# A change to a kernel

A Trainium2 kernel in Tile. Each change is traced through the code before it is run; then its result is given, and at the end why.

## The inputs

From the reference program:

~~~python
D_MODEL = 1024
BATCH = 1
SEQ = 512
DEPTH = 1
N_META = 16
CHUNK = 64
N_PAD = CHUNK - N_META
GLA_HEADS = 4
GLA_DK = 128
GLA_DV = 256
GLA_KEY = GLA_HEADS * GLA_DK
GLA_VAL = GLA_HEADS * GLA_DV
GATE_RANK = 16
GATE_TAU = 16.0
SSM_WIDTH = D_MODEL
SSM_GROUP = 16
SSM_GROUPS = SSM_WIDTH // SSM_GROUP
SSM_STATE = 64
D_FF = 4 * D_MODEL
EPS = 1e-6
Q_END = GLA_KEY
K_END = Q_END + GLA_KEY
V_END = K_END + GLA_VAL
R_END = V_END + GLA_VAL
A_END = R_END + GATE_RANK
U_END = A_END + SSM_WIDTH
G1_END = U_END + D_MODEL
IN_WIDTH = G1_END + D_MODEL
N_HEADS = 8
QK_NOPE_DIM = 64
QK_ROPE_DIM = 32
V_HEAD_DIM = 64
Q_LORA_RANK = 384
KV_LORA_RANK = 256
ROPE_BASE = 10000.0
Q_BLOCK = 128
QK_DIM = QK_NOPE_DIM + QK_ROPE_DIM
ATTN_WIDTH = N_HEADS * V_HEAD_DIM
CONV_CHANNELS = 512
CONV_KERNEL = 31
N_GROUPS = 4
EXPERTS_PER_GROUP = 8
TOP_K_IN_GROUP = 2
D_EXPERT = 128
IN_COLS = Q_LORA_RANK + KV_LORA_RANK + QK_ROPE_DIM + 2 * CONV_CHANNELS + 2 * D_MODEL
def setup_inputs(seed=0):
    out = dict(first_inputs(seed))
    for name, value in second_inputs(seed + 1).items():
        if name != "x":
            out[name + "_2"] = value
    return out
def setup_inputs(seed=0):
    import zlib
    import numpy as np
    out = dict(_drawn_inputs(seed))
    spreads = {}
    factors = {'a_re': 8.0,
     'b_re': 3.301,
     'b_im': 3.365,
     'c_re': 3.314,
     'c_im': 3.359,
     'b_glu': 4.515,
     'ada_b_2': 5.447,
     'norm1_g_2': 8.0,
     'norm2_g_2': 8.0,
     'q_norm_g_2': 8.0,
     'w_uq_2': 4.716,
     'kv_norm_g_2': 8.0,
     'conv_b_2': 8.0,
     'conv_ln_g_2': 8.0,
     'conv_ln_b_2': 8.0,
     'router_group_b_2': 8.0,
     'router_expert_b_2': 8.0,
     'final_norm_g_2': 2.754}
    for name, (base, spread) in spreads.items():
        noise = np.random.default_rng([zlib.crc32(name.encode()), seed]).standard_normal(out[name].shape)
        drawn = base * np.exp(spread * noise) if base else spread * noise
        out[name] = __import__('jax').numpy.asarray(drawn.astype(out[name].dtype))
    for name, factor in factors.items():
        out[name] = (out[name] * factor).astype(out[name].dtype)
    return out
~~~

## The kernel

This version passes the check below. Parts that the changes do not touch are left out, as marked.

~~~python
import itertools
import math
from contextlib import ExitStack, contextmanager
import numpy as np
import concourse.bass as bass
import concourse.tile as tile
from concourse import mybir
from concourse._compat import with_exitstack
F32 = mybir.dt.float32
F32R = mybir.dt.float32r
I32 = mybir.dt.int32
BF16 = mybir.dt.bfloat16
AF = mybir.ActivationFunctionType
OP = mybir.AluOpType
PSUM = bass.MemoryType.PSUM
DRAM = bass.MemoryType.DRAM
SEQ = 512
DM = 1024
# ... lines 19 to 24 left out
SPREAD = 14
# ... lines 26 to 44 left out
def helpers(e):
# ... lines 46 to 48 left out
    def wload(src, n):
        raw = e.wp.tile([128, 2048], F32, name="raw", tag="raw", bufs=e.raw_bufs)
        e.last_load = nc.sync.dma_start(raw[:, :n], src)
        return raw
    def wsplit(src, k, c, sub=nc.vector):
        n = k * c
        raw = wload(src.rearrange("p k c -> p (k c)"), n)
        hi = e.wp.tile([128, 2048], F32R, name="whi", tag="whi", bufs=e.w_bufs)
# ... lines 57 to 60 left out
    def wsplit_to(src, hi, lo, n, sub=nc.vector):
        raw = wload(src.rearrange("p k c -> p (k c)"), n)
# ... lines 63 to 66 left out
    def row_bc(pool, src, name, bufs=1):
        t = pool.tile([128, DM], F32, name=name, tag="row", bufs=bufs)
# ... lines 69 to 71 left out
    def mm3(out, a, b, ks, asl, bsl, first=True, last=True):
# ... lines 73 to 95 left out
        return h, nc.vector.scalar_tensor_tensor(lo, src, scale, hi.bitcast(F32), op0=OP.mult, op1=OP.subtract)
# ... lines 97 to 99 left out
        nc.scalar.activation(y, sumsq, AF.Sqrt, scale=inv_n, bias=e.eps[:p])
# ... lines 101 to 115 left out
    V = nc.vector
# ... lines 117 to 119 left out
    def T(name):
        if name not in tmp:
            tmp[name] = sp.tile([128, 32], F32, name="q_" + name, bufs=1)
        return tmp[name]
# ... lines 124 to 126 left out
        V.tensor_scalar(k, x, 1.4426950408889634, MAGIC, op0=OP.mult, op1=OP.add)
# ... lines 128 to 132 left out
        V.tensor_scalar(p, r, cs[7], None, op0=OP.mult)
# ... lines 134 to 136 left out
        V.tensor_scalar(z, k, 127.0, 8388608.0, op0=OP.add, op1=OP.mult)
        V.tensor_copy(ki, z)
        V.scalar_tensor_tensor(out, p, 1.0, ki.bitcast(F32), op0=OP.add, op1=OP.mult)
# ... lines 140 to 156 left out
    V.scalar_tensor_tensor(s, s, 1.0, r, op0=OP.add, op1=OP.mult)
# ... lines 158 to 162 left out
    V.tensor_scalar(c, c, 1.0, None, op0=OP.add)
# ... lines 164 to 167 left out
    V.tensor_scalar(h, m, 2.0, None, op0=OP.is_ge)
# ... lines 169 to 239 left out
    V = nc.vector
# ... lines 241 to 288 left out
    V = nc.vector
# ... lines 290 to 321 left out
def ssm_load(e, sp, ei):
# ... lines 323 to 325 left out
    T = sp.tile([128, 4, 2, 128], F32, name="Tb", bufs=1)
# ... lines 327 to 331 left out
def ssm_main(e, sp, ei, CL, U, T):
# ... lines 333 to 340 left out
    for q in range(4):
        o = y[:, q * 128:(q + 1) * 128]
        for g2 in range(2):
            nc.tensor.matmul(y[64 * g2:64 * g2 + 64, q * 128:(q + 1) * 128],
                             lhsT=U[:, g2, q, 2:66], rhs=T[:, q, g2, :], start=True, stop=False,
                             skip_group_check=True)
# ... lines 347 to 375 left out
def normed(e, pool, x, g_row, sh_row=None, rsqrt=None):
    nc = e.nc
    rs = row_rms(e, pool, [x], 128, 1.0 / DM, rsqrt)
    xs = pool.tile([128, DM], F32, name="nxs", tag="nxs", bufs=2)
    nc.vector.scalar_tensor_tensor(xs, x, rs, g_row, op0=OP.mult, op1=OP.mult)
# ... lines 381 to 421 left out
def behind(e, last):
    with ExitStack() as s:
        for i in last:
            s.enter_context(e.tc.issue_after(i.ins))
        yield
# ... lines 427 to 439 left out
def gate_weights(e, pool):
    nc = e.nc
    raw = pool.tile([128, 8, 32], F32, name="war", bufs=1)
# ... lines 443 to 452 left out
    V = nc.vector
# ... lines 454 to 469 left out
    nc.scalar.activation(az, az, AF.Exp, scale=-1.0)
# ... lines 471 to 476 left out
    V = nc.vector
# ... lines 478 to 498 left out
        nc.scalar.activation(q, p, AF.Copy, scale=128.0 ** -0.5)
# ... lines 500 to 508 left out
        nc.scalar.activation(th, p, AF.Tanh, scale=0.5)
# ... lines 510 to 513 left out
def gla_chain(e, pool, h, bp, parts):
    nc = e.nc
    V = nc.vector
# ... lines 517 to 532 left out
    nc.scalar.activation(E1, d1f, AF.Exp, scale=s)
    nc.scalar.activation(E2, d1f, AF.Exp, scale=-s)
# ... lines 535 to 546 left out
    nc.scalar.activation(E4, d4, AF.Exp, scale=-s)
    V.tensor_mul(E4, E4, k)
    nc.scalar.activation(E3, br, AF.Exp, scale=s)
# ... lines 550 to 596 left out
    rs = e.rsqrt(pool, ss, 1.0 / 256, 4)
# ... lines 598 to 626 left out
    V = nc.vector
# ... lines 628 to 656 left out
def load_gs(e, ghi, glo):
    nc = e.nc
    V = nc.vector
    for t in range(4):
        raw = e.wload(e.gs_dram[t * 128:(t + 1) * 128], DM)
# ... lines 662 to 673 left out
    V = nc.vector
# ... lines 675 to 678 left out
        nc.scalar.activation(tb, pb, AF.Tanh, scale=0.5, bias=e.hb[:, 8 + mm:9 + mm])
        V.tensor_scalar(tb, tb, 0.5, 0.5, op0=OP.mult, op1=OP.add)
# ... lines 681 to 706 left out
def mixer_out(e, pool):
    nc, A = e.nc, e.A
    V = nc.vector
# ... lines 710 to 716 left out
    def rows(t, ps2):
        rs = row_rms(e, pool, ps2, 128, 1.0 / DM, e.rsqrt_act)
        y = pool.tile([128, DM], F32, name="my", bufs=1)
        for half, p in enumerate(ps2):
            s = slice(half * 512, half * 512 + 512)
            V.scalar_tensor_tensor(y[:, s], p, rs, g1[:, s], op0=OP.mult, op1=OP.mult)
            V.tensor_add(e.h1[:, t, s], e.h1[:, t, s], y[:, s])
        return normed(e, pool, e.h1[:, t], g2, rsqrt=e.rsqrt_act)
# ... lines 725 to 732 left out
    w0 = split_unit(e, e.mb2, A["w_ff1"][0], nc.gpsimd)
# ... lines 734 to 746 left out
def ada_part(e, pool, i):
    nc, A = e.nc, e.A
    V = nc.vector
    acc = pool.tile([128, DM], F32, name="aacc", bufs=1)
    for k in range(8):
        raw = pool.tile([128, DM], F32, name="araw", bufs=2)
# ... lines 753 to 758 left out
    for half in range(2):
        s = slice(half * 512, half * 512 + 512)
        d = slice(i * DM + half * 512, i * DM + half * 512 + 512)
        row = pool.tile([1, 2, 512], F32, name="arow", bufs=1)
# ... lines 763 to 770 left out
    V = nc.vector
# ... lines 772 to 814 left out
def ffn_end(e, pool):
    nc, A = e.nc, e.A
    V = nc.vector
# ... lines 818 to 823 left out
    def done(t, half):
# ... lines 825 to 828 left out
    def rows(t, n=1):
        sq = pool.tile([128, 2, 2], F32, name="fsq", bufs=2)
        V.tensor_add(sq[:, 0, :n], ss[:, t:t + n, 0], ss[:, t:t + n, 1])
        rs = e.rsqrt_act(pool, sq[:, 0, :n], 1.0 / DM, n)
        for i in range(n):
            x1 = e.h1[:, t + i]
            V.scalar_tensor_tensor(x1, acc[:, t + i], rs[:, i:i + 1], x1, op0=OP.mult, op1=OP.add)
            jk = pool.tile([128, DM], BF16, name="njk", tag="njk", bufs=1)
            nc.scalar.activation(jk, x1, AF.Square, accum_out=sq[:, 1, i:i + 1])
            nc.sync.dma_start(e.x1_dram[(t + i) * 128:(t + i + 1) * 128], x1)
        rs = e.rsqrt_act(pool, sq[:, 1, :n], 1.0 / DM, n)
        out = []
        for i in range(n):
            xs = pool.tile([128, DM], F32, name="nxs", tag="nxs", bufs=2)
            V.scalar_tensor_tensor(xs, e.h1[:, t + i], rs[:, i:i + 1], m1, op0=OP.mult, op1=OP.mult)
            for h in range(2):
                (V if t != 2 and h else nc.gpsimd).tensor_add(xs[:, H[h]], xs[:, H[h]], sh1[:, H[h]])
            out.append(xs)
        return out
# ... lines 848 to 900 left out
    V = nc.vector
# ... lines 902 to 932 left out
    V.scalar_tensor_tensor(s, s, 1.0, r, op0=OP.add, op1=OP.mult)
# ... lines 934 to 938 left out
    V.tensor_scalar(c, c, 1.0, None, op0=OP.add)
# ... lines 940 to 942 left out
    V.tensor_scalar(h, m, 2.0, None, op0=OP.is_ge)
    V.scalar_tensor_tensor(b, h, -2.0, m, op0=OP.mult, op1=OP.add)
    V.tensor_scalar(h, h, -2.0, 1.0, op0=OP.mult, op1=OP.add)
def conv_in(e, pool, m, between):
    nc, A = e.nc, e.A
    V = nc.vector
    with behind(e, () if m else e.turned):
        w = e.wsplit(A["w_cv"][m], 8, 256)
    (pb, _, _), = proj_f(e, w, 1, e.h2, [(0, SEQ)])
    tb = pool.tile([128, 512], F32, name="ctb", bufs=2)
    nc.scalar.activation(tb, pb, AF.Tanh, scale=0.5)
    if m == 3:
        between()
    (pa, _, _), = proj_f(e, w, 0, e.h2, [(0, SEQ)])
# ... lines 957 to 963 left out
def conv_tap(e, m, k, eng=None, tmp=None):
    nc = e.nc
    y = e.cy[:, m]
    src = e.cu[:, m, k:k + SEQ]
    w = e.cw[:, m * 31 + k:m * 31 + k + 1]
    if k == 0:
        nc.scalar.activation(y, src, AF.Identity, scale=w, bias=vec(e, "conv_b_2", m))
    elif eng is None:
        nc.vector.scalar_tensor_tensor(y, src, w, y, op0=OP.mult, op1=OP.add)
    else:
        if eng is nc.scalar:
            nc.scalar.activation(tmp, src, AF.Copy, scale=w)
# ... lines 976 to 1000 left out
def conv_norm(e, pool):
    nc = e.nc
    V = nc.vector
    ag = pool.tile([128, 4, 2], F32, name="bag", bufs=1)
    blk = lambda t: e.cy[:, :, t * 128:(t + 1) * 128]
    def turned(t, dst):
# ... lines 1007 to 1009 left out
        nc.scalar.copy(dst, p.rearrange("p (m t) -> p m t", m=4))
# ... lines 1011 to 1016 left out
    def norm(t):
        V.tensor_scalar(blk(t), blk(t), ag[:, t, 0:1], rs[:, t:t + 1], op0=OP.subtract, op1=OP.mult)
# ... lines 1019 to 1024 left out
    rs = e.rsqrt(pool, ag[:, :, 1], 1.0, 4)
# ... lines 1026 to 1037 left out
def latents_proj(e, T):
    nc, A = e.nc, e.A
    for b in range(3):
        w, p0 = e.lat[b] if b < len(e.lat) else (e.wsplit(A["w_lat"][b], 8, 256), None)
        for t2 in range(2):
            p = p0 if p0 is not None and t2 == 0 else lat_half(e, w, t2)
            for j in range(2):
                nc.scalar.copy(T[t2 * 2 + j][:, b * 256:b * 256 + 256], p[:, j * 256:j * 256 + 256])
def latents_norm(e, pool, x, t, pk):
    nc = e.nc
    V = nc.vector
    for k0, nk, dst, gname in ((0, 3, e.ql, "q_norm_g_2"), (3, 2, e.kl, "kv_norm_g_2")):
        n = nk * 128
        xs = x[:, k0 * 128:k0 * 128 + n]
        rs = row_rms(e, pool, [xs], 128, 1.0 / n)
        V.tensor_scalar(xs, xs, rs, None, op0=OP.mult)
# ... lines 1054 to 1060 left out
def key_rope(e, pool, pk):
    nc = e.nc
    V = nc.vector
# ... lines 1064 to 1068 left out
    for i, R in ((0, slice(64, 128)), (1, slice(0, 64))):
        nc.scalar.copy(e.kt[i][0][R], p[R])
        V.tensor_sub(e.kt[i][1][R], p[R], e.kt[i][0][R].bitcast(F32))
def gate_steps(e, pool, slots):
    nc, A = e.nc, e.A
    jobs = [(g, m) for g in range(2) for m in range(8)]
    def load(i):
        g, m = jobs[i]
        w = slots[i % 2]
# ... lines 1078 to 1081 left out
    for i, (g, m) in enumerate(jobs):
# ... lines 1083 to 1086 left out
        e.mm3(p, w, e.h2, range(4), slice(0, 128), slice(0, SEQ), last=False)
        yield
        e.mm3(p, w, e.h2, range(4, 8), slice(0, 128), slice(0, SEQ), first=False)
        th = e.gth[i % 2]
        nc.scalar.activation(th, p, AF.Tanh, scale=0.5)
        nc.scalar.dma_start(e.gate_dram[g, m], th)
        yield
def attention(e, pool, conv):
    nc, A = e.nc, e.A
    V = nc.vector
    scale = 96.0 ** -0.5
    e.vs = e.unit(e.mb, "vs", F32R).rearrange("p (t h d) -> p t h d", t=4, h=8)
    slot = [e.wp.tile([128, 2048], F32R, name=n, tag=n, bufs=e.w_bufs) for n in ("whi", "wlo", "whi", "wlo")]
# ... lines 1100 to 1109 left out
    def kproj(pair):
        state["pk"] = pk = e.ps()
        e.mm3(pk, wk, e.kl, range(2), slice(pair * 128, pair * 128 + 128), slice(0, 512))
    def kcopy(h):
        pk, k = state["pk"], e.kt[h % 2]
        N = slice(64 * (h % 2), 64 * (h % 2) + 64)
        nc.scalar.copy(k[0][N], pk[N])
        V.tensor_sub(k[1][N], pk[N], k[0][N].bitcast(F32))
    def qproj(h):
        odd = h % 2
        p = e.ps()
        e.mm3(p, wq, e.ql, range(3), slice(odd * 128, odd * 128 + 128), slice(0, 512))
        m = e.u6[:, 2048 + 512 * odd:2560 + 512 * odd]
        V.tensor_mul(m, p, e.cs[odd])
        nc.scalar.copy(e.qs[odd][0], m)
        V.tensor_sub(e.qs[odd][1], m, e.qs[odd][0].bitcast(F32))
    def scores(g):
        h, t = divmod(g, 4)
        q, k = e.qs[h % 2], e.kt[h % 2]
        ts = slice(t * 128, t * 128 + 128)
# ... lines 1130 to 1136 left out
        V.reduce_max(st[:, 0:1], p, axis=mybir.AxisListType.X)
        V.tensor_scalar(st[:, 1:2], st[:, 0:1], -scale, None, op0=OP.mult)
        nc.scalar.activation(P, p, AF.Exp, scale=scale, bias=st[:, 1:2], accum_out=st[:, 2:3])
        V.reciprocal(st[:, 3:4], st[:, 2:3])
        nc.scalar.activation(P, P, AF.Copy, scale=st[:, 3:4])
        return P
    def transposed(g, P):
# ... lines 1144 to 1149 left out
        nc.scalar.copy(PT[0][:, :, c:c + 128], src)
        return V.tensor_sub(PT[1][:, :, c:c + 128], src, PT[0][:, :, c:c + 128].bitcast(F32))
    def values(g2):
# ... lines 1153 to 1161 left out
        if t2 == 1:
            odd = h % 2
            sl = e.osl
            nc.scalar.copy(sl[64:128], po[64:128])
# ... lines 1166 to 1169 left out
    for t in range(4):
        p = e.ps()
        e.mm3(p, e.kl, wv, range(2), slice(t * 128, t * 128 + 128), slice(0, 512))
        src = p.rearrange("p (h d) -> p h d", h=8)
        nc.scalar.copy(e.vs[:, t, :, 0:64], src)
# ... lines 1175 to 1178 left out
    for g in range(32):
# ... lines 1180 to 1192 left out
        with e.tc.issue_after(last.ins):
# ... lines 1194 to 1202 left out
def mix2(e, pool, wslots):
    nc, A = e.nc, e.A
    V = nc.vector
# ... lines 1206 to 1210 left out
    for m in range(4):
        f = e.cf[:, m]
        th = e.pt[3 + m % 2]
        nc.scalar.activation(th, f, AF.Tanh, scale=e.hcg[:, m:m + 1], bias=e.hcb[:, m:m + 1])
        V.tensor_scalar(f, f, vec(e, "conv_ln_g_2", m), vec(e, "conv_ln_b_2", m), op0=OP.mult, op1=OP.add)
        V.scalar_tensor_tensor(f, th, 1.0, f, op0=OP.add, op1=OP.mult)
        nc.scalar.activation(ch[:, m], f, AF.Copy, scale=0.5)
# ... lines 1218 to 1223 left out
    pieces = iter([*expert_pieces(e, 0, wslots[0]), (wslots[1][1], A["w_ed"][1])])
    for g in range(2):
        src = (ah, al) if g else (ch, cl)
        for half in range(2):
            w = ws()
            for b in range(4):
# ... lines 1230 to 1236 left out
                e.mm3(p, w, src, range(4), slice(b * 128, b * 128 + 128), slice(0, 512))
                if g == 0:
                    V.scalar_tensor_tensor(mixed[:, m], th, 1.0, p, op0=OP.add, op1=OP.mult)
                else:
                    V.scalar_tensor_tensor(th, th, 1.0, p, op0=OP.add, op1=OP.mult)
                    (nc.gpsimd if b < MIX_POOL[half] else V).tensor_add(th, th, mixed[:, m])
                    nc.scalar.activation(mh[:, m], th, AF.Copy, scale=0.5)
                    V.scalar_tensor_tensor(ml[:, m], th, 0.5, mh[:, m].bitcast(F32), op0=OP.mult, op1=OP.subtract)
                yield
            if g == 0 and half == 0:
                ats = e.unit(e.mb, "ats", F32R)
                ah, al = v4(ats[:, :2048]), v4(ats[:, 2048:])
                for m in range(4):
                    nc.scalar.copy(ah[:, m], e.at[:, m])
                    V.tensor_sub(al[:, m], e.at[:, m], ah[:, m].bitcast(F32))
    e.mix = (mh, ml)
def mixer2_out(e, pool, wslots):
    nc, A = e.nc, e.A
    V = nc.vector
    gt1 = pool.tile([128, DM], F32, name="gt1")
    bufs = e.wbufs
    def split(i):
        raw, hi, lo = (b[:, 1024 * (i % 2):1024 * (i % 2) + 1024] for b in bufs)
        e.last_load = nc.sync.dma_start(raw, A["w_out_2"][i // 2][:, 4 * (i % 2):4 * (i % 2) + 4].rearrange("p k c -> p (k c)"))
        nc.scalar.copy(hi, raw)
        V.tensor_sub(lo, raw, hi.bitcast(F32))
        return tuple(w.rearrange("p (k c) -> p k c", k=4) for w in (hi, lo))
    nxt = split(0)
    pieces = [*expert_pieces(e, 1, wslots[1])][:2] + [p for j in (2, 3, 4) for p in expert_pieces(e, j, wslots[j])]
    row = lambda i: e.ada_dram[:, i * DM:(i + 1) * DM]
    mc, sc = e.m2c, e.sh2c
    nc.sync.dma_start(gt1, row(2).to_broadcast([128, DM]))
    for t in range(4):
        nc.sync.dma_start(e.x2[:, t], e.x1_dram[t * 128:(t + 1) * 128])
    for dst, i in ((mc, 4), (sc, 3)):
        nc.sync.dma_start(dst, row(i).rearrange("o (k p) -> p (o k)", p=128))
    ss = pool.tile([128, 4, 4], F32, name="x2ss")
    jk = pool.tile([128, 256], BF16, name="x2jk")
    pl = e.ps()
    def router():
        V.scalar_tensor_tensor(mc, mc, 1.0, vec(e, "norm2_g_2"), op0=OP.add, op1=OP.mult)
        w = pool.tile([128, 8, 36], F32, name="rsh")
        col = lambda c: c[:, :, None].to_broadcast([128, 8, 36])
        V.tensor_mul(w, e.rw, col(sc))
# ... lines 1281 to 1284 left out
        V.tensor_mul(e.rw, e.rw, col(mc))
    def product(p, w, half, t):
        for i in range(12):
            k, j = divmod(i, 3)
            nc.tensor.matmul(p, lhsT=e.mix[j == 2][:, 4 * half + k, t * 128:t * 128 + 128], rhs=w[j == 1][:, k],
                             start=(half == 0 and i == 0 and t % 2 == 0), stop=(half == 1 and i == 11),
                             skip_group_check=True)
    def add(p, blk, t):
        c = slice(blk * 256, blk * 256 + 256)
        V.tensor_mul(p, p, gt1[:, c])
        x = e.x2[:, t, c]
        V.tensor_add(x, x, p)
        nc.scalar.activation(jk, x, AF.Square, accum_out=ss[:, t, blk:blk + 1])
    def turned(blk, t):
        p = e.ps()
        for j in range(2):
# ... lines 1301 to 1309 stand in the diff
                             skip_group_check=True)
    def scale(t, n=1):
        sq = pool.tile([128, 2], F32, name="x2s", bufs=4)
        V.reduce_sum(sq[:, :n], ss[:, t:t + n], axis=mybir.AxisListType.X)
# ... lines 1314 to 1325 stand in the diff
        if i < 7:
            nxt = split(i + 1)
            with e.tc.issue_after(e.last_load.ins):
                for piece in pieces[(0, 1, 3, 4, 6, 7, 9)[i]:(1, 3, 4, 6, 7, 9, 11)[i]]:
# ... lines 1330 to 1332 left out
        for t in range(4):
# ... lines 1334 to 1340 left out
            if r:
                logits(*r.pop(0))
            if q:
                b1, t1 = q.pop(0)
# ... lines 1345 to 1358 stand in the diff
        n = math.prod(sh)
        v = next(v for v in left if v[1] + n <= v[0].shape[1])
        v[1] += n
        t = v[0][:, v[1] - n:v[1]]
        if len(sh) > 1:
            names = "abcd"[:len(sh)]
            t = t.rearrange(f"p ({' '.join(names)}) -> p {' '.join(names)}", **dict(zip(names, sh)))
        return t
    return cut
def route(e, pool, T):
    nc = e.nc
    V = nc.vector
# ... lines 1371 to 1373 left out
    def first_max(x, sh, name):
        n = sh[-1]
        bc = lambda a: a[(slice(None),) * len(sh) + (None,)].to_broadcast([128, *sh])
        m, q, b, oh = T(name + "m", *sh[:-1]), T(name + "q", *sh), T(name + "b", *sh[:-1]), T(name + "o", *sh)
        V.reduce_max(m, x, axis=X)
        yield m, oh
        V.tensor_tensor(q, x, bc(m), op=OP.is_ge)
        yield
        d = e.desc[(slice(None),) + (None,) * (len(sh) - 1) + (slice(8 - n, None),)]
        V.tensor_mul(q, q, d.to_broadcast([128, *sh]))
        yield
        V.reduce_max(b, q, axis=X)
        yield
        V.tensor_tensor(oh, q, bc(b), op=OP.is_equal)
    first, top = first_max(el, (4, 4, 8), "e1"), first_max(g, (4, 4), "g")
# ... lines 1389 to 1404 left out
    oh = T("oh", 2, 4, 4, 8)
    for i, o in enumerate((o1, o2)):
        V.tensor_mul(oh[:, i], o, ogb)
    ohf = oh.rearrange("p a t g x -> p a (t g x)")
# ... lines 1409 to 1414 left out
        if t < 4:
            nc.tensor.matmul(p[:, t * 32:t * 32 + 32], lhsT=e.tri16, rhs=M[:, t], start=(t == 0), stop=True)
    pr2 = T("pr2", 2, 4, 32)
# ... lines 1418 to 1427 stand in the diff
    V.tensor_scalar(mc, mc, MAGIC, -MAGIC, op0=OP.add, op1=OP.add)
    e.rounds = pool.tile([128, 1], I32, name="rounds")
    V.tensor_copy(e.rounds, mc)
    e.route = (og, gm, m1, m2)
    e.scr = pr2
def route_weights(e, T):
    nc = e.nc
    V = nc.vector
# ... lines 1436 to 1441 left out
    V.reduce_sum(s[:, 1], d, axis=X)
# ... lines 1443 to 1445 left out
    V.reduce_sum(s[:, 0], ge, axis=X)
    w = T("w", 4)
    V.tensor_scalar(w, x, 1.0, None, op0=OP.add)
    V.tensor_mul(w, w, s[:, 0])
# ... lines 1450 to 1457 stand in the diff
    V.tensor_mul(e.scr, e.ohf, e.efirst[:, None, None, :].to_broadcast([128, 2, 4, 32]))
    V.reduce_sum(first, e.scr, axis=mybir.AxisListType.X)
    V.tensor_scalar(past, e.rank, 64.0, OUT, op0=OP.is_ge, op1=OP.mult)
    V.tensor_add(past, past, e.rank)
# ... lines 1462 to 1496 stand in the diff
    for i in range(2):
        yield wg[i] if isinstance(wg, list) else wg[:, i], e.A["w_eg"][j][:, i]
    yield wd, e.A["w_ed"][j]
def expert_weights(e, j, slot, which=slice(0, 3)):
    for dst, src in list(expert_pieces(e, j, slot))[which]:
        e.nc.sync.dma_start(dst, src)
def expert_rows(e, xg, j, idx):
    e.nc.gpsimd.indirect_dma_start(out=xg, out_offset=None, in_=e.h3_dram,
                                   in_offset=bass.IndirectOffsetOnAxis(ap=idx[:, j:j + 1], axis=0),
                                   bounds_check=SEQ - 1, oob_is_err=False)
def expert_in(e, xT, xg):
    nc = e.nc
    for half in range(2):
        p = e.ps()
        for i in range(4):
            k = half * 4 + i
            nc.tensor.transpose(p[:, i * 128:(i + 1) * 128], xg[:, k * 128:(k + 1) * 128], e.ident)
        for i in range(4):
            k = half * 4 + i
            if i % 2:
                nc.vector.tensor_scalar(xT[:, k], p[:, i * 128:(i + 1) * 128], e.m2c[:, k:k + 1], e.sh2c[:, k:k + 1],
                                        op0=OP.mult, op1=OP.add)
            else:
                nc.scalar.activation(xT[:, k], p[:, i * 128:(i + 1) * 128], AF.Identity, scale=e.m2c[:, k:k + 1],
                                     bias=e.sh2c[:, k:k + 1])
    return xT
def expert_up(e, j, xT, wg):
    nc = e.nc
    V = nc.vector
    p = e.ps()
    for k in range(8):
        for i in range(2):
            s = slice(64 * i, 64 * i + 64)
            nc.tensor.matmul(p[s, 0:256], lhsT=xT[:, k, s], rhs=(wg[i] if isinstance(wg, list) else wg[:, i])[:, k], start=(k == 0), stop=(k == 7))
    th = e.eth[j % 2]
    nc.scalar.activation(th, p[:, 0:128], AF.Tanh, scale=0.5)
    V.scalar_tensor_tensor(th, th, 1.0, p[:, 0:128], op0=OP.add, op1=OP.mult)
    V.tensor_mul(th, th, p[:, 128:256])
def expert_turn(e, j):
# ... lines 1536 to 1538 left out
    nc.scalar.activation(e.ehT[j % 2], p[:, 0:128], AF.Copy, scale=0.5)
def expert_down(e, j, wd, w, y):
    nc = e.nc
    for half in range(2):
        c = slice(half * 512, half * 512 + 512)
        p = e.ps()
        for i in range(2):
            s = slice(64 * i, 64 * i + 64)
            nc.tensor.matmul(p[s], lhsT=e.ehT[j % 2][:, s], rhs=wd[:, i, c], start=True, stop=True)
        nc.vector.scalar_tensor_tensor(y[:, c], p, w[:, j:j + 1], e.gt2[:, c], op0=OP.mult, op1=OP.mult)
HALVES = (slice(0, 512), slice(512, 1024))
def split_rows(e, y, hl, oh, tok):
    nc = e.nc
    V = nc.vector
    for t in range(4):
        V.tensor_scalar(oh[:, t * 128:t * 128 + 128], e.ones, tok[:, t:t + 1], None, op0=OP.is_equal)
    for c in HALVES:
        nc.scalar.copy(hl[0][:, c], y[:, c])
        V.tensor_sub(hl[1][:, c], y[:, c], hl[0][:, c].bitcast(F32))
def spread_mm(e, ps, ys, ohs, t, first=True, last=True):
    ts = slice(t * 128, t * 128 + 128)
    for p, c in zip(ps, HALVES):
        mm = [(oh[:, ts], y[:, c]) for yy, oh in zip(ys, ohs) for y in yy]
# ... lines 1562 to 1571 left out
def gather_back(e):
    for t, a in ((0, 0), (1, 0), (0, 1), (2, 0), (1, 1), (3, 0), (2, 1), (3, 1)):
        e.nc.gpsimd.indirect_dma_start(out=e.x2[:, t], out_offset=None, in_=e.y_dram,
                                       in_offset=bass.IndirectOffsetOnAxis(ap=e.back[:, a, t:t + 1], axis=0),
                                       bounds_check=SPREAD * 128 - 1, oob_is_err=False, compute_op=OP.add)
def final_out(e, pool, t, gf, out):
    nc = e.nc
    V = nc.vector
    ss = pool.tile([128, 2], F32, name="fss", bufs=4)
    jk = pool.tile([128, DM], BF16, name="fjk")
    parts = HALVES if t == 3 else (slice(0, 1024),)
# ... lines 1583 to 1591 left out
    nc.scalar.activation(e.x2[:, t, hi], g, AF.Copy, scale=r)
    for i, h in enumerate(parts):
        (nc.scalar if i else nc.sync).dma_start(out[0, t * 128:(t + 1) * 128, h], e.x2[:, t, h])
def norm_in(e, pool):
    nc, A = e.nc, e.A
    V = nc.vector
# ... lines 1598 to 1605 left out
    def diag(i):
        n = sizes[i][1]
        nc.scalar.activation(jk[:n], xs[i][:n], AF.Square, accum_out=ss[:n, i:i + 1])
        rs = e.rsqrt_act(pool, ss[:n, i:i + 1], 1.0 / DM, 1, n)
        V.tensor_scalar(d[:n, i, :n], e.ident[:n, :n], rs, None, op0=OP.mult)
    pm = e.ps()
    e.normed = []
    for half in range(2):
# ... lines 1614 to 1620 left out
        c = slice(NMETA + 256 * half, NMETA + 256 * half + 256)
        for k in range(8):
            last = e.split_ps(hi[:, k, c], lo[:, k, c], ps[k // 2][:, k % 2 * 256:k % 2 * 256 + 256], vec(e, "g_mix_pre", k))
        e.normed.append([i.ins for i in last])
        if half == 0:
# ... lines 1626 to 1632 left out
            nc.scalar.copy(hi[:, :, :NMETA], xm)
# ... lines 1634 to 1636 left out
    V = nc.vector
# ... lines 1638 to 1640 left out
def block(ctx, tc, A, out, stop=None, dbg=None):
# ... lines 1642 to 1652 left out
    V = nc.vector
    dram = lambda name, shape: e.dr.tile(shape, F32, name=name, bufs=1)
# ... lines 1655 to 1657 left out
    e.gs_dram = dram("gs_dram", [SEQ, DM])
    e.x1_dram = dram("x1_dram", [SEQ, DM])
    e.rope_dram = dram("rope_dram", [3, 16, SEQ])
# ... lines 1661 to 1675 left out
    e.lg = c.tile([128, 4, 36], F32, name="lg")
    e.ones16 = c.tile([128, 128], BF16, name="ones16")
    nc.gpsimd.memset(e.ones16, 1.0)
    e.tri16 = c.tile([128, 128], BF16, name="tri16")
# ... lines 1680 to 1687 stand in the diff
    e.sh2c = c.tile([128, 8], F32, name="sh2c")
    e.h3_dram = dram("h3_dram", [SEQ, DM])
    e.y_dram = dram("y_dram", [SPREAD * 128, DM])
    e.hg = c.tile([128, 8], F32, name="hg")
# ... lines 1692 to 1699 left out
    e.wp = ctx.enter_context(P(name="wp", bufs=2, **Lf))
# ... lines 1701 to 1708 left out
    with P(name="tp0", bufs=1, **R) as tp:
        norm_in(e, tp)
        with tc.issue_after(e.normed[0][0]), tc.issue_after(e.normed[0][1]):
# ... lines 1712 to 1718 left out
    with P(name="sc", bufs=1, **R) as sc:
        with P(name="up", bufs=1, **Lf) as up:
            u_proj(e, up, ws)
        with tc.issue_after(e.normed[1][1]):
# ... lines 1723 to 1738 left out
    with P(name="gt", bufs=1, **R) as gtp:
        kz = gtp.tile([128, 112], F32, name="kz")
        with tc.issue_after(last.ins):
# ... lines 1742 to 1746 left out
    first = gla_proj(e, gp, 0, ws, parts[0])
# ... lines 1748 to 1812 left out
    with P(name="ms", bufs=1, **Lf) as mp:
# ... lines 1814 to 1816 left out
        weave(z_ssm(e, mp, ws, tz), load_gs(e, ghi, glo))
        constants2(e, mp)
        mix_ssm(e, mp, ws, (ghi, glo), tz)
# ... lines 1820 to 1825 left out
    with P(name="f1", bufs=1, **Lf) as fp:
        e.ca = fp.tile([128, 8], F32, name="ca")
        cv = vec(e, "c_2")
        nc.scalar.activation(e.ca, cv, AF.Tanh, scale=0.5)
        V.scalar_tensor_tensor(e.ca, e.ca, 1.0, cv, op0=OP.add, op1=OP.mult)
        V.tensor_scalar(e.ca, e.ca, 0.5, None, op0=OP.mult)
# ... lines 1832 to 1847 left out
    with P(name="b0", bufs=1, **Lf) as bp2:
        e.mask = bp2.tile([128, 4, SEQ], BF16, name="mask")
# ... lines 1850 to 1856 left out
        e.at = e.u6[:, :2048].rearrange("p (m t) -> p m t", m=4)
# ... lines 1858 to 1871 left out
        with P(name="b1", bufs=1, **Lf) as bq:
            posi = bq.tile([128, SEQ], I32, name="posi")
            nc.scalar.dma_start(posi, A["pos"].to_broadcast([128, SEQ]))
            posf = bq.tile([128, SEQ], F32, name="posf")
# ... lines 1876 to 1902 left out
        with P(name="b2a", bufs=1, **Lf) as bq:
# ... lines 1904 to 1910 left out
            wslots = [(e.unit(e.mb2, f"wg{i}").rearrange("p (g k c) -> p g k c", g=2, k=8), wd[:, i]) for i in range(2)]
            attention(e, bq, itertools.chain(conv_steps(e), conv_norm(e, bq), mix2(e, bq, wslots)))
# ... lines 1913 to 1918 left out
    wslots.append([mw.tile(sh, F32, name=f"{n}2") for n, sh in shapes])
    e.wbufs = [e.wp.tile([128, 2048], dt, name="wse", tag=n, bufs=2) for n, dt in (("whi", F32), ("raw", F32R), ("raw", F32R))]
    a, b, c = (e.wp.tile([128, 2048], F32, name="wse", tag=n, bufs=2) for n in ("wlo", "wlo", "whi"))
    up = lambda w: w.rearrange("p (k c) -> p k c", k=8)
    wslots.append(([up(a), up(b)], c.rearrange("p (g d) -> p g d", g=2)))
    s4 = ctx.enter_context(ExitStack())
    mw = s4.enter_context(P(name="mw2", bufs=1, **R))
    wslots.append([mw.tile(sh, F32, name=f"{n}4") for n, sh in shapes])
    with P(name="b4", bufs=1, **Lf) as bq:
# ... lines 1928 to 1931 left out
        mixer2_out(e, bq, wslots)
    if stop == 5:
        return dbg(e)
# ... lines 1935 to 1941 stand in the diff
    T = carve(c[:, 0], c[:, 1])
    e.efirst = kp.tile([128, 32], F32, name="efirst")
    nc.gpsimd.iota(e.efirst, pattern=[[64, 32]], base=0, channel_multiplier=0, allow_small_or_imprecise_dtypes=True)
    rnd = kp.tile([128, 1], F32, name="rnd")
    V.memset(rnd, 0.0)
    e.gt2 = kp.tile([128, DM], F32, name="gt2")
# ... lines 1948 to 1970 stand in the diff
                    expert_weights(e, i, slot)
                    expert_rows(e, xg, i, idx)
                    expert_in(e, xT, xg)
                    expert_up(e, i, xT, slot[0])
                    expert_turn(e, i)
                    expert_down(e, i, slot[1], w, y)
                    split_rows(e, y, hl, oh1, tok[:, i])
                    spread(e, [hl], [oh1])
                for i in range(3):
                    expert_weights(e, i, wslots[i])
# ... lines 1981 to 1989 stand in the diff
            split_rows(e, ys[j % 3], hl[j % 2], ohs[j % 2], tok0[:, j])
        def down(j):
            late = j >= SPREAD
            y = ys[j % 3]
            expert_down(e, j, wslots[j % n][1], w0, y)
            if late and j > 10:
                split(j)
            elif not late:
                e.last_load = nc.sync.dma_start(e.y_dram[j * 128:j * 128 + 128], y)
        pieces = [p for j in range(n, 16) for p in expert_pieces(e, j, wslots[j % n])]
# ... lines 2000 to 2005 stand in the diff
            if j < 13:
                expert_rows(e, xgs[(j + 3) % 4], j + 3, idx0)
            if j > 0:
                expert_turn(e, j - 1)
            if j < 16:
                expert_up(e, j, xT[j % 2], wslots[j % n][0])
            if j - 2 in groups:
                spread(e, hl, ohs)
            if j > 0:
                down(j - 1)
            with tc.issue_after(e.last_load.ins):
                for piece in pieces[int(RATE * j):int(RATE * (j + 1))]:
                    nc.sync.dma_start(*piece)
            if j == 11:
# ... lines 2020 to 2022 left out
                ohs = [hp.tile([128, SEQ], F32R, name=f"oh{i}") for i in range(2)]
# ... lines 2024 to 2038 left out
def _blk(w, width=256):
    k, n = w.shape
# ... lines 2041 to 2043 left out
def prepare(inp):
# ... lines 2045 to 2101 left out
    A["pos"] = pos.reshape(1, SEQ)
# ... lines 2103 to 2129 left out
def kernel(**inputs):
# ... lines 2131 to 2135 left out
    for name, a in prepared.items():
        arrays[f"in_{name}_dram"] = a
        args.append(nc.dram_tensor(f"in_{name}_dram", a.shape, mybir.dt.from_np(a.dtype), kind="ExternalInput").ap())
    args.append(nc.dram_tensor("out_0_dram", (1, SEQ, DM), F32, kind="ExternalOutput").ap())
# ... lines 2140 to 2143 left out
~~~

## The check

Each version is built for the chip and then run in the instruction-level simulator with its race detector on. The run must end, and the outputs must be finite and agree with the reference within bounds. A version can fail by a data race, a semaphore race, a deadlock, NaN or inf, wrong values, a read of memory that it has not written, or a refusal by the build. The simulator fills memory that was never written with NaN and refuses most reads of bytes that still belong to an earlier tile. Tile gives a tile its slot at its first write; tiles of one tag take their slots in the order in which the code first writes them, while other ready work may be reordered; a deadlock over slots is found when the kernel is built.

## Change 1, to the kernel above

~~~diff
--- before.py
+++ after.py
@@ -1301,9 +1301,9 @@
             c = blk * 256 + j * 128
             nc.tensor.transpose(p[:, j * 128:(j + 1) * 128], e.x2[:, t, c:c + 128], e.ident)
         hf = pool.tile([128, 2, 128], F32, name="hf", bufs=2)
-        nc.scalar.copy(hf.rearrange("p j t -> p (j t)"), p[:, :256])
-        return hf
+        return hf, nc.scalar.copy(hf.rearrange("p j t -> p (j t)"), p[:, :256])
     def logits(hf, blk, t):
+        hf = hf[0]
         for j in range(2):
             k = blk * 2 + j
             nc.tensor.matmul(pl[:, t * 36:t * 36 + 36], lhsT=hf[:, j], rhs=e.rw[:, k], start=(k == 0 and t == 0), stop=(k == 7),
@@ -1314,12 +1314,12 @@
         return e.rsqrt(pool, sq[:, :n], 1.0 / DM, n)
     def rows(t, rs):
         V.scalar_tensor_tensor(e.lg[:, t], pl[:, t * 36:t * 36 + 36], rs, e.rb, op0=OP.mult, op1=OP.add)
-        if t == 0:
-            e.h3 = [e.wp.tile([128, 2, DM], F32, name="h3", tag=n, bufs=2) for n in ("whi", "raw")]
+        return t, rs
+    def store(t, rs):
         h3 = e.h3[t // 2][:, t % 2]
         nc.scalar.activation(h3, e.x2[:, t], AF.Copy, scale=rs)
-        nc.sync.dma_start(e.h3_dram[t * 128:(t + 1) * 128], h3)
-    q, r = [], []
+        e.last_store = nc.sync.dma_start(e.h3_dram[t * 128:(t + 1) * 128], h3)
+    q, r, done = [], [], []
     for i in range(8):
         blk, half = divmod(i, 2)
         w = nxt
@@ -1345,14 +1345,18 @@
                 r.append((turned(b1, t1), b1, t1))
             q.append((blk, t))
             if blk == 3 and t >= 2:
-                rows(t - 2, scale(t - 2))
+                done.append(rows(t - 2, scale(t - 2)))
     logits(*r.pop(0))
     (b1, t1), = q
     hf = turned(b1, t1)
+    e.h3 = [e.wp.tile([128, 2, DM], F32, name="h3", tag=n, bufs=2) for n in ("whi", "raw")]
+    with behind(e, hf[1:]):
+        for a in done:
+            store(*a)
     logits(hf, b1, t1)
     rs = scale(2, 2)
-    rows(2, rs[:, 0:1])
-    rows(3, rs[:, 1:2])
+    for t in range(2, 4):
+        store(*rows(t, rs[:, t - 2:t - 1]))
 def carve(*views):
     left = [[v, 0] for v in views]
     def cut(name, *sh):
@@ -1418,10 +1422,11 @@
     V.tensor_mul(pr2.rearrange("p a t x -> p a (t x)"), ohf, p[:, None, :128].to_broadcast([128, 2, 128]))
     e.rank = pool.tile([128, 2, 4], F32, name="rank")
     V.reduce_sum(e.rank, pr2, axis=X)
-    e.place = pool.tile([128, 2, 8, 32], F32, name="place")
+    e.place = pool.tile([128, 8, 32], F32, name="place")
+    e.place16 = pool.tile([128, 8, 32, 2], BF16, name="place16")
     e.ohf = oh.rearrange("p a t g x -> p a t (g x)")
-    pl = e.place[:, 0].rearrange("p (a t) x -> p a t x", a=2)
-    V.tensor_mul(pl, e.ohf, e.tid[:, None, :, None].to_broadcast([128, 2, 4, 32]))
+    nc.gpsimd.tensor_mul(e.place16, oh.rearrange("p a t g x -> p (a t) (g x)")[:, :, :, None].to_broadcast([128, 8, 32, 2]),
+                         e.tid[:, :, None, :].to_broadcast([128, 8, 32, 2]))
     mc = T("mc", 1)
     V.reduce_max(mc, p[:, 128:160], axis=X)
     V.tensor_scalar(mc, mc, 1.0 / 64, 31.5 / 64, op0=OP.mult, op1=OP.add)
@@ -1450,8 +1455,7 @@
     comb = T("comb", 2, 4)
     V.reciprocal(comb[:, 0], w)
     V.tensor_mul(comb[:, 1], comb[:, 0], x)
-    pl = e.place.rearrange("p v (a t) x -> p v a t x", a=2)
-    V.tensor_mul(pl[:, 1], e.ohf, comb[:, :, :, None].to_broadcast([128, 2, 4, 32]))
+    V.tensor_mul(e.place.rearrange("p (a t) x -> p a t x", a=2), e.ohf, comb[:, :, :, None].to_broadcast([128, 2, 4, 32]))
 def route_back(e, pool, T):
     V = e.nc.vector
     first, past = T("r0", 2, 4), T("rp", 2, 4)
@@ -1462,35 +1466,36 @@
     V.tensor_add(first, first, past)
     e.back = pool.tile([128, 2, 4], I32, name="back")
     V.tensor_copy(e.back, first)
-def slot_sums(e, oh, v):
-    nc = e.nc
+def slot_sums(e, oh, place):
     p = e.ps()
-    n = 16 * (v.stop - v.start)
+    n = math.prod(place.shape[2:]) // 2
     for h in range(2):
         for i in range(8):
-            nc.tensor.matmul(p[64 * h:64 * h + 64, 0:n], lhsT=oh[:, i], rhs=e.place[:, v, i, h::2],
-                             start=(i == 0), stop=(i == 7), skip_group_check=True)
-    return p
-def slots(e, pool, oh, rnd=None):
+            e.nc.tensor.matmul(p[64 * h:64 * h + 64, 0:n], lhsT=oh[:, i], rhs=place[:, i, h::2],
+                               start=(i == 0), stop=(i == 7), skip_group_check=True)
+    return p[:, :n]
+def slots(e, pool, rnd=None):
     V = e.nc.vector
     rk = e.rank
     if rnd is not None:
         rk = pool.tile([128, 2, 4], F32, name="srk")
         V.scalar_tensor_tensor(rk, rnd.to_broadcast([128, 8]).rearrange("p (a t) -> p a t", a=2), -64.0, e.rank,
                                op0=OP.mult, op1=OP.add)
+    oh = pool.tile([128, 8, 64], BF16, name="soh")
     V.tensor_tensor(oh, rk.rearrange("p a t -> p (a t)")[:, :, None].to_broadcast([128, 8, 64]),
                     e.cnt[:, None, :].to_broadcast([128, 8, 64]), op=OP.is_equal)
-    p = slot_sums(e, oh, slice(0, 1))
+    p = slot_sums(e, oh, e.place16).rearrange("p (x v) -> p x v", v=2)
     idx = pool.tile([128, 16], I32, name="sidx")
-    V.tensor_scalar(idx, p[:, 0:16], float(2 * SEQ), None, op0=OP.add)
+    add = lambda out, c: V.scalar_tensor_tensor(out, p[:, :, 0], float(c), p[:, :, 1], op0=OP.add, op1=OP.add)
+    add(idx, 2 * SEQ)
     tok = pool.tile([128, 16, 4], F32, name="stok")
     for t in range(4):
-        V.tensor_scalar(tok[:, :, t], p[:, 0:16], float(2 * SEQ - 128 * t), None, op0=OP.add)
-    return idx, tok
-def slot_weights(e, pool, oh):
-    p = slot_sums(e, oh, slice(1, 2))
+        add(tok[:, :, t], 2 * SEQ - 128 * t)
+    return idx, tok, oh
+def slot_weights(e, pool, oh, ohf):
+    e.nc.scalar.copy(ohf, oh)
     w = pool.tile([128, 16], F32, name="swt")
-    e.nc.vector.tensor_copy(w, p[:, 0:16])
+    e.nc.vector.tensor_copy(w, slot_sums(e, ohf, e.place))
     return w
 def expert_pieces(e, j, slot):
     wg, wd = slot
@@ -1680,8 +1685,11 @@
     V.tensor_sub(e.tri16, e.tri, e.ident)
     e.desc = c.tile([128, 8], F32, name="desc")
     nc.gpsimd.iota(e.desc, pattern=[[-1, 8]], base=8, channel_multiplier=0, allow_small_or_imprecise_dtypes=True)
-    e.tid = c.tile([128, 4], F32, name="tid")
-    nc.gpsimd.iota(e.tid, pattern=[[128, 4]], base=-2 * SEQ, channel_multiplier=1, allow_small_or_imprecise_dtypes=True)
+    e.tid = c.tile([128, 8, 2], F32, name="tid")
+    nc.gpsimd.iota(e.tid[:, :, 0], pattern=[[0, 8]], base=0, channel_multiplier=1, allow_small_or_imprecise_dtypes=True)
+    for a in range(2):
+        nc.gpsimd.iota(e.tid[:, 4 * a:4 * a + 4, 1], pattern=[[128, 4]], base=-2 * SEQ, channel_multiplier=0,
+                       allow_small_or_imprecise_dtypes=True)
     e.cnt = c.tile([128, 64], F32, name="cnt")
     nc.gpsimd.iota(e.cnt, pattern=[[1, 64]], base=0, channel_multiplier=0, allow_small_or_imprecise_dtypes=True)
     e.m2c = c.tile([128, 8], F32, name="m2c")
@@ -1935,7 +1943,7 @@
     sL.close()
     mw = ctx.enter_context(P(name="mw1", bufs=1, **Lf))
     wslots.append([mw.tile(sh, F32, name=f"{n}5") for n, sh in shapes])
-    expert_weights(e, 5, wslots[5])
+    expert_weights(e, 5, wslots[5], slice(0, 1))
     a, b, c = e.h3[0], e.h3[1], e.wp.tile([128, 2, DM], F32, name="rows", tag="raw", bufs=2)
     xgs = [a[:, 0], a[:, 1], b[:, 0], b[:, 1]]
     kp = ctx.enter_context(P(name="kp", bufs=1, **Lf))
@@ -1948,23 +1956,24 @@
     nc.scalar.dma_start(e.gt2, e.ada_dram[:, 5 * DM:6 * DM].to_broadcast([128, DM]))
     route(e, kp, T)
     nr = nc.values_load(e.rounds[0:1, 0:1], min_val=1, max_val=8)
-    oh = T("soh", 8, 64)
-    idx0, tok0 = slots(e, kp, oh)
+    with tc.issue_after(e.last_store.ins):
+        expert_weights(e, 5, wslots[5], slice(1, 2))
+    idx0, tok0, oh0 = slots(e, kp)
     e.eth, e.ehT = (e.pair, e.tri), (e.vec[:, 0:128], e.vec[:, 128:256])
     nc.gpsimd.iota(e.ones, pattern=[[1, 128]], base=0, channel_multiplier=0, allow_small_or_imprecise_dtypes=True)
     n = len(wslots)
     flat = lambda w: w.rearrange("p a b c -> p (a b c)") if len(w.shape) == 4 else w.rearrange("p a c -> p (a c)")
     def more_rounds():
         cut = carve(*[flat(w) for w in wslots[2]])
-        y, xg, xT, oh = cut("y", DM), cut("xg", DM), cut("xT", 8, 128), cut("oh", 8, 64)
+        y, xg, xT, ohf = cut("y", DM), cut("xg", DM), cut("xT", 8, 128), cut("oh", 8, 64)
         with tc.For_i(1, nr):
             with P(name="mo2", bufs=1, **Lf) as mp:
                 hl = [mp.tile([128, DM], F32R, name=f"hl{i}") for i in range(2)]
                 oh1 = mp.tile([128, SEQ], F32R, name="oh1")
                 V.tensor_scalar(rnd, rnd, 1.0, None, op0=OP.add)
-                idx, tok = slots(e, mp, oh, rnd)
+                idx, tok, oh = slots(e, mp, rnd)
                 route_weights(e, cut)
-                w = slot_weights(e, mp, oh)
+                w = slot_weights(e, mp, oh, ohf)
                 nc.gpsimd.memset(xg, 0.0)
                 for i in range(16):
                     slot = wslots[i % 2]
@@ -1981,9 +1990,9 @@
     more_rounds()
     for j in range(3):
         expert_rows(e, xgs[j], j, idx0)
+    expert_weights(e, 5, wslots[5], slice(2, 3))
     route_weights(e, T)
     route_back(e, kp, T)
-    w0 = slot_weights(e, kp, oh)
     with P(name="mo", bufs=1, **Lf) as mp:
         ys = [mp.tile([128, DM], F32, name="ey"), c[:, 0], c[:, 1]]
         def split(j):
@@ -2000,6 +2009,7 @@
         groups = range(SPREAD + 1, 14, 2)
         xT = [mp.tile([128, 8, 128], F32, name=f"xT{i}") for i in range(2)]
         expert_in(e, xT[0], xgs[0])
+        w0 = slot_weights(e, kp, oh0, T("soh", 8, 64))
         for j in range(17):
             if j < 15:
                 expert_in(e, xT[(j + 1) % 2], xgs[(j + 1) % 4])
~~~

### Trace

1. Hunks in order.
 - `turned` returns a pair of the hf tile and its scalar copy; `logits` unpacks it with `hf = hf[0]`.
 - `rows` loses the h3 store. The new `store` writes `e.h3[t // 2][:, t % 2]` and `e.h3_dram`, and sets `e.last_store`.
 - The loop collects `done`. The h3 tiles (tags whi and raw) are now taken after the loop.
 - `route`: `place` becomes [128, 8, 32] F32; the new `place16` is [128, 8, 32, 2] BF16, written on gpsimd.
 - `route_weights` writes `place` without the v index.
 - `slot_sums` takes a place tile. `slots` makes its own BF16 `soh` and forms indices from two PSUM columns. `slot_weights` copies oh to F32 first.
 - `e.tid` becomes [128, 8, 2], filled by three iotas.
 - `block`: the weights of slot 5 load in three pieces, `oh0` replaces `oh`, and `w0` is formed after the first `expert_in`.

2. Does every caller handle the pair? `r.append((turned(b1, t1), b1, t1))` puts the pair in the first place, and `logits(*r.pop(0))` unpacks it. The last `hf = turned(b1, t1)` is also a pair. `hf[1:]` is a one-element tuple holding the copy, and `behind` uses `i.ins` on it. That copy is on ScalarE, so the edge holds only the ScalarE activations of `store`. The copy needs the transposes of block 3, t 3 and nothing from `store`, so the edge closes no cycle.

3. Do the h3 tiles get slots? Tag whi with bufs=2 already holds the first of `e.wbufs` and the tile `c` in wslots; tag raw holds the two F32R halves. h3[0] is first written by store(0) and takes a slot when a whi tile is finished. The first of `e.wbufs` is finished after split(7), traced at i = 6. h3[1] is first written by store(2), after every product is traced. The later tile "rows" on tag raw is first written in `route`, after h3[1]. The order is whole.

4. `done` holds rs of t = 0 while scale(1) makes another. `sq` has bufs=4. The tile inside `e.rsqrt` is allocated in left-out lines, so its bufs is not printed. store(0) needs rs of t = 0, x2 and the h3 slot, none of them a result of scale(1), so no cycle appears in the printed dependences. This stays a small unknown.

5. `e.last_store` is set four times before `block` reads it. It is a sync DMA, and the weights DMA is on sync too. Slices (0,1), (1,2) and (2,3) of the three pieces cover both halves of wg and wd. `more_rounds` uses wslots 0, 1 and 2 only, so slot 5 is complete before expert 5 reads it.

6. `e.tid`: the first iota has step 0 over 8 and channel multiplier 1, so plane 0 holds the partition number 0 to 127. For a = 0 and 1, plane 1 gets -1024, -896, -768, -640. All 16 elements are written. In BF16, integers to 127 are exact, and 896 = 7·128, 768 and 640 are exact too. The products with a one-hot are exact. The gpsimd operands (`oh` in SBUF scratch, `e.tid`, `place16`) are all in SBUF, which GpSimd may access. Each pattern has at most three free dims, as the removed multiply had.

7. `slot_sums` by hand: for `place16`, `math.prod((32, 2)) // 2` is 32; for `place` it is 16. At i = 0, h = 0, lhsT is oh[:, 0], [128, 64] BF16, and rhs is [128, 16, 2] BF16, so both sides have one dtype. The output is p[0:64, 0:32]. At h = 1 it is p[64:128, 0:32], in other quadrants, so its start clears nothing of h = 0. Column 2x + v holds plane v of x, and `"p (x v) -> p x v"` reads it that way. The F32 call pairs `ohf` with `place`, both F32.

8. The index line: `add = lambda out, c: V.scalar_tensor_tensor(out, p[:, :, 0], float(c), p[:, :, 1], op0=OP.add, op1=OP.add)`. Where do its inputs live? `p` is a rearranged view of what `slot_sums` returns, `p[:, :n]` of `e.ps()`, the matmul output, hence PSUM. So in0 and in1 of one VectorE instruction are both tensors in PSUM. The PSUM page of the Trainium skill says a VectorE instruction may take at most one tensor input from PSUM, and that the chip, given two, reads the second as zeros without an error. Pointer scalars are exempt, but `p[:, :, 1]` is a [128, 16] tensor, not a scalar.

9. Could this be one of the exempt cases? The exceptions named are pointer scalars and the two MATCH_VALUE_LOAD pairs; `scalar_tensor_tensor` is neither. The removed lines had one PSUM input, `p[:, 0:16]`, with an immediate. Printed uses elsewhere keep to one: `V.tensor_mul(p, p, gt1[:, c])` and `V.scalar_tensor_tensor(th, th, 1.0, p[:, 0:128], ...)` pair PSUM with SBUF. The new operand is illegal, and it is met five times per call: idx once, tok four times.

10. What if it were let through with the second input read as zero? Then idx for token 5 of t = 0 would be 5 + 0 + 1024 = 1029 instead of 5 - 1024 + 1024 = 5. `bounds_check=SEQ - 1` would drop every row, and the tok equality would not match. That would give wrong output. Only a simulator that adds both planes faithfully, with a build that has no check, would give a right result: 5, or 1024 for an empty slot, as before.

11. Remaining places. `soh` in `T` is now cut after the small scratch of `route_weights`; carve is first-fit and some sizes are left out, so the fit is not fully summable. `ohf` shares tile c with `ys[1]` and `ys[2]`, but it is read by the matmuls before down(1) writes `ys[1]`, and Tile orders accesses within one tile. kp grows by 1 KiB for `soh` (place drops 1 KiB, place16 adds 1 KiB), and tid's slot grows by 32 bytes; the total cannot be formed.

12. Weighing: the one definite fault is the pair of PSUM inputs in `add`, reached on every schedule in the first `slots(e, kp)`. It breaks an operand rule of the hardware, so a refusal when the kernel is built is the likeliest outcome. Wrong values come next, if the operand is read as zeros. A pass remains possible if neither the builder nor the simulator holds the rule. The rsqrt buffers and the carve order rank far lower.

Verdict before the run: the build refuses it (chance of passing: 21 in 100).

### Result

The version was refused by the build.

~~~text
AssertionError: scalar_tensor_tensor: in0 and in1 cannot both be in PSUM; an instruction reads at most one non-scalar input from PSUM (copy one to SBUF first)
  line 2139, in tile_gla_ssm_block__then__attention_conv_moe_block: block(ctx, tc, dict(zip(names, aps[:-1])), aps[-1])
  line 1961, in block: idx0, tok0, oh0 = slots(e, kp)
  line 1490, in slots: add(idx, 2 * SEQ)
  line 1489, in <lambda>: add = lambda out, c: V.scalar_tensor_tensor(out, p[:, :, 0], float(c), p[:, :, 1], op0=OP.add, op1=OP.add)
~~~

## Trying a fix

Steps 8 and 12 found this fault: `add(idx, 2 * SEQ)` at line 1490 gives `scalar_tensor_tensor` both `p[:, :, 0]` and `p[:, :, 1]` from PSUM. One plane can pass through SBUF; `tok[:, :, 0]` can hold it and serve all five results without another tile.

~~~diff
--- before.py
+++ after.py
@@ -1487,9 +1487,10 @@
     p = slot_sums(e, oh, e.place16).rearrange("p (x v) -> p x v", v=2)
     idx = pool.tile([128, 16], I32, name="sidx")
-    add = lambda out, c: V.scalar_tensor_tensor(out, p[:, :, 0], float(c), p[:, :, 1], op0=OP.add, op1=OP.add)
-    add(idx, 2 * SEQ)
     tok = pool.tile([128, 16, 4], F32, name="stok")
-    for t in range(4):
-        add(tok[:, :, t], 2 * SEQ - 128 * t)
+    V.tensor_scalar(tok[:, :, 0], p[:, :, 0], float(2 * SEQ), None, op0=OP.add)
+    V.tensor_add(tok[:, :, 0], tok[:, :, 0], p[:, :, 1])
+    V.tensor_copy(idx, tok[:, :, 0])
+    for t in range(1, 4):
+        V.tensor_scalar(tok[:, :, t], tok[:, :, 0], float(-128 * t), None, op0=OP.add)
     return idx, tok, oh
 def slot_weights(e, pool, oh, ohf):
~~~

Each instruction now has at most one PSUM input, and the integers stay exact: token 5 gives 5 + 1024 - 1024, an empty slot 1024. No tile is added. What the refusal may have hidden is the space for `soh` in `kp` and `mo2`, the late cut of `soh` from `T`, and the slots of the h3 tiles. These rest on left-out lines and keep the forecast below certainty. Chance of passing: 77 in 100.

The patched version was refused by the build.

~~~text
ValueError: Not enough space for pool "mo2" with 11.40625 kb per partition, max_allocated=0 in MemoryType.SB. There was 11.28125 kb per partition left
  Pool allocated at kernel.py:1971
  line 2152, in kernel: tile_gla_ssm_block__then__attention_conv_moe_block(tc, list(prepared), *args)
~~~

### A second try, on top of the first

The first fault is gone; a shortage of space that it hid now shows. In `mo2`, `hl` takes 8192 bytes, `oh1` 2048, `soh` 1024, `stok` 256, `sidx` and `swt` 64 each and `srk` 32: 11680, the 11.40625 kb of the message, against 11.28125 left, 128 bytes short. The line that set it off is `oh = pool.tile([128, 8, 64], BF16, name="soh")`, which adds 1024 bytes to `mo2` and to `kp`. Trimming 128 bytes would not do: `ey` and two `xT` need 12288 in `mo`. A repair has to free 1024 bytes of `kp`. `place` has the size of `pr2`, whose sums are finished before `route_weights` writes `place`; only `route_back` overwrites it, and `place16` is free by then.

~~~diff
--- before.py
+++ after.py
@@ -1423,5 +1423,5 @@
     e.rank = pool.tile([128, 2, 4], F32, name="rank")
     V.reduce_sum(e.rank, pr2, axis=X)
-    e.place = pool.tile([128, 8, 32], F32, name="place")
+    e.place = pr2.rearrange("p a t x -> p (a t) x")
     e.place16 = pool.tile([128, 8, 32, 2], BF16, name="place16")
     e.ohf = oh.rearrange("p a t g x -> p a t (g x)")
@@ -1460,6 +1460,7 @@
     V = e.nc.vector
     first, past = T("r0", 2, 4), T("rp", 2, 4)
-    V.tensor_mul(e.scr, e.ohf, e.efirst[:, None, None, :].to_broadcast([128, 2, 4, 32]))
-    V.reduce_sum(first, e.scr, axis=mybir.AxisListType.X)
+    scr = e.place16[:, :, :, 0].rearrange("p (a t) x -> p a t x", a=2)
+    V.tensor_mul(scr, e.ohf, e.efirst[:, None, None, :].to_broadcast([128, 2, 4, 32]))
+    V.reduce_sum(first, scr, axis=mybir.AxisListType.X)
     V.tensor_scalar(past, e.rank, 64.0, OUT, op0=OP.is_ge, op1=OP.mult)
     V.tensor_add(past, past, e.rank)
~~~

With 1024 bytes freed, 12576 remain for the 11680 of `mo2` and the 12288 counted in `mo`. The scratch of `route_back` holds multiples of 64 up to 1984, exact in BF16, and `place16` has had its last read. `place` is read for `w0` before `down(2)` overwrites that memory. Unprinted tiles of `mo`, the late cut of `soh` from `T` and unprinted uses of `e.scr` remain as risks. Chance of passing: 74 in 100.

The patched version passed the check.

The run confirms that the patches together pass the check; it tested no hunk alone, and the patched version was not run on a chip. It cures both faults. "only `route_back` overwrites it" is false: `ys` also names `c[:, 0]` and `c[:, 1]`, so `down(1)` or `down(2)` overwrites that scratch later. "A repair has to free 1024 bytes of `kp`" says more than the printed sums: `mo` lacked at least 12288 - 11552 = 736 bytes, and its unprinted tiles may raise that. `place` gives up its own tile. For the operand rule, copying one plane to a small SBUF tile would also do.

## Why change 1 failed

The deciding rule is the builder's: an instruction reads at most one non-scalar input from PSUM. The PSUM page of the Trainium skill gives the same limit for VectorE. Before the change, one PSUM column and an immediate formed each index, so the rule was kept.

The second rule is one of space: pools that are open together share each partition's bytes, so growth in `kp` leaves less for the pools opened while it stays open.

On a chip. The build refuses this version, so no program exists and nothing reaches a chip.

The trace in hindsight. Step 8 decided the first fault and step 9 ruled out the exemptions. Step 10's arithmetic, 5 + 0 + 1024 = 1029, is sound but was not run.

The second fault lay where step 11 looked: it counted the growth of `kp` by 1 KiB but not the same growth of `mo2`, and left the total open. Step 12 then weighed the rsqrt buffers and the carve order, and did not name space as a risk. It was false in calling the PSUM pair the one definite fault and in leaving a pass possible if no tool held that rule: `mo2` was already too large in change 1, since the first patch added no tile.

The patched version leaves `store` and the late cut of `soh` from `T` as they were and passed, so the doubts of step 4 and of the carve order did not come true in the check.

To carry over. When a change folds two PSUM columns into one VectorE instruction, trace each tensor operand back to its tile and count the inputs that lie in PSUM: more than one non-scalar is refused. When a change adds a tile to a pool, sum the pools that are open together with it, at each point where another one opens.
